# A change to a kernel

A Trainium2 kernel in raw Bass. Each change is traced through the code before it is run; then its result is given, and at the end why.

## The inputs

From the reference program:

~~~python
D_MODEL = 1024
BATCH = 1
SEQ = 1024
DEPTH = 1
DEC_BATCH = 8
DEC_SEQ = 8
PAST_LEN = 2048
PAGE_SIZE = 128
HEAD_DIM = 64
A_WIDTH = D_MODEL // 2
N_HEADS_A = A_WIDTH // HEAD_DIM
IDX_HEADS = 4
IDX_DIM = 64
IDX_SCALE = (IDX_HEADS * IDX_DIM) ** -0.5
ATT_SCALE = HEAD_DIM ** -0.5
TOPK_MAX = 256
Q_BLOCK = 128
REL_BUCKETS = 32
REL_MAX_DIST = 128
HEAD_B = 64
B_WIDTH = D_MODEL // 2
N_HEADS_B = B_WIDTH // HEAD_B
D_DECAY = 64
D_AAA = 64
D_GATE = 128
GN_EPS = 64e-5
D_FF = 4 * D_MODEL
RMS_EPS = 1e-6
RWKV_SPLIT = (B_WIDTH, D_DECAY, B_WIDTH, B_WIDTH, D_AAA, D_GATE)
RWKV_COLS = 3 * B_WIDTH + D_DECAY + D_AAA + D_GATE
RWKV_OFF = 3 * A_WIDTH + IDX_HEADS * IDX_DIM + IDX_DIM + IDX_HEADS
SPLIT_SIZES = (A_WIDTH, A_WIDTH, A_WIDTH, IDX_HEADS * IDX_DIM, IDX_DIM, IDX_HEADS, RWKV_COLS, D_MODEL, D_MODEL)
N_COLS = RWKV_OFF + RWKV_COLS + 2 * D_MODEL
kernel_name = 'hybrid_dsa_rwkv7_gated_step'
~~~

The reference program's inputs, by name, type and shape:

~~~text
x_prompt: float32 [1, 1024, 1024]
x_sample: float32 [8, 8, 1024]
cache_k: float32 [160, 128, 8, 64]
cache_v: float32 [160, 128, 8, 64]
cache_idx_k: float32 [160, 128, 64]
state_wkv: float32 [8, 8, 64, 64]
state_shift: float32 [8, 1024]
page_table: int32 [8, 16]
rel_bias: float32 [32, 8]
norm_mix: float32 [1024]
w_in: float32 [1024, 5700]
rwkv_mu: float32 [1792]
rwkv_w0: float32 [512]
rwkv_w2: float32 [64, 512]
rwkv_a0: float32 [512]
rwkv_a2: float32 [64, 512]
rwkv_g2: float32 [128, 512]
rwkv_k_k: float32 [512]
rwkv_k_a: float32 [512]
rwkv_r_k: float32 [8, 64]
rwkv_ln_w: float32 [512]
rwkv_ln_b: float32 [512]
w_branch_a: float32 [512, 1024]
w_branch_b: float32 [512, 1024]
w_out: float32 [1024, 1024]
norm_mlp: float32 [1024]
w_mlp_in: float32 [1024, 4096]
w_mlp_out: float32 [4096, 1024]
norm_final: float32 [1024]
~~~

## The kernel

This version passes the check below. Parts that the changes do not touch are left out, as marked.

~~~python
import itertools
from contextlib import ExitStack
import concourse.bass as bass
import numpy as np
from concourse import mybir
F32 = mybir.dt.float32
BF16 = mybir.dt.bfloat16
I32 = mybir.dt.int32
ALU = mybir.AluOpType
ACT = mybir.ActivationFunctionType
AX = mybir.AxisListType
ds = bass.ds
# ... lines 13 to 34 left out
class Prog:
# ... lines 36 to 46 left out
    def ps(self, name, shape, stack):
        return stack.enter_context(self.nc.psum_tensor(self._name(name), shape, F32))
# ... lines 49 to 70 left out
class Chain:
    def __init__(self, eng, sem):
        self.eng, self.sem, self.n, self.seen = eng, sem, 0, 0
    def mark(self, ins):
        self.n += 1
        ins.then_inc(self.sem, 1)
# ... lines 77 to 80 left out
    def done(self, ins):
        self.mark(ins)
        self.wait()
    def restart(self):
        assert self.seen == self.n, "wait before the loop, and at the end of its body"
# ... lines 86 to 121 left out
def load_and_norm(nc, p, x_prompt, x_sample, state_shift, gain, w_in):
# ... lines 123 to 127 left out
    xt = p.sb("xT", [128, 2, KO, 128], stack=own)
# ... lines 129 to 131 left out
    const_made, neg_made, g_in, eps_set, squared, rooted, chain, scaled, h_turned, h_kept, x_turned, x_kept = (p.sem("ln_" + n) for n in (
# ... lines 133 to 137 left out
    with own, nc.Block() as block:
        @block.sync
        def _(sp):
            for n in range(NI):
                if n >= RING:
                    sp.wait_ge(scaled, n - RING + 1)
                    sp.wait_ge(x_turned, n - RING + 1)
# ... lines 145 to 149 left out
            sp.wait_ge(x_turned, NI - RING + 1)
# ... lines 151 to 166 left out
        def _(pe):
            def turn_h(n):
                pe.wait_ge(scaled, n + 1)
                if n >= 2:
                    pe.wait_ge(h_kept, 2 * n - 2)
# ... lines 172 to 175 left out
            def turn_x(n):
                r = W[n] if n < NI else TS + NB
                pe.wait_ge(x_in[n % RING], 16 * (n // RING + 1) + (16 if n == NI else 0))
                if n >= 2:
                    pe.wait_ge(x_kept, 2 * n - 2)
# ... lines 181 to 183 left out
                ins.then_inc(x_turned, 1)
# ... lines 185 to 189 left out
        def _(act):
# ... lines 191 to 196 left out
            def keep_x(n):
                act.wait_ge(x_turned, n + 1)
                if n >= 2:
                    act.wait_ge(p.x_stored[n % 2], 16 * (n // 2))
                for half in range(2):
                    src = xp_[:, n % 2, half * 512:half * 512 + 512].rearrange("p (k t) -> p k t", k=4)
                    nc.scalar.copy(xt[:, n % 2, 4 * half:4 * half + 4, 0:W[n]], src[:, :, 0:W[n]]).then_inc(x_kept, 1)
                if n == NI:
                    src = xp_[:, n % 2, :].rearrange("p (k t) -> p k t", k=KO)[:, :, TS:TS + NB]
                    nc.scalar.copy(p.hT[:, :, NT:NTX], src).then_inc(x_kept, 1)
                act.wait_ge(x_kept, 2 * n + 2)
                act.dma_start(xt_d[:, :, n * 128:n * 128 + W[n]], xt[:, n % 2, :, 0:W[n]]).then_inc(p.x_stored[n % 2], 16)
# ... lines 209 to 217 left out
            act.wait_ge(x_kept, 2 * N + 1)
# ... lines 219 to 221 left out
        def _(dve):
# ... lines 223 to 231 left out
            def keep_h(n):
                dve.wait_ge(h_turned, n + 1)
                for half in range(2):
                    src = hp[:, n % 2, half * 512:half * 512 + 512].rearrange("p (k t) -> p k t", k=4)[:, :, 0:W[n]]
                    gains = g[:, 4 * half:4 * half + 4].rearrange("p (k o) -> p k o", o=1).to_broadcast([128, 4, W[n]])
                    V.tensor_tensor(p.hT[:, 4 * half:4 * half + 4, n * 128:n * 128 + W[n]], src, gains, ALU.mult)\
                        .then_inc(h_kept, 1)
# ... lines 239 to 244 left out
            dve.wait_ge(h_kept, 2 * N)
# ... lines 246 to 264 left out
def project_score_select(nc, p, w_in, rel_bias, one_hot, idxk_prompt, idxk_sample, cache_idx_k, page_table, shift_prompt,
# ... lines 266 to 299 left out
    B = p.ps("first_banks", [128, 8, 512], own)
# ... lines 301 to 306 left out
    S = {n: p.sem("ps_" + n) for n in names}
# ... lines 308 to 347 left out
    with own, nc.Block() as block:
        @block.sync
        def _(sp):
# ... lines 351 to 363 left out
            def once():
# ... lines 365 to 405 left out
                sp.dma_start(p.h_d.rearrange("k p t -> p k t"), p.hT[:, :, 0:NT]).then_inc(S["h_kept"], 16)
# ... lines 407 to 454 left out
            sp.wait_ge(S["h_kept"], 16)
# ... lines 456 to 613 left out
        def _(act):
            def keep():
                for n, (_, width, blk) in enumerate(blocks):
                    m_ = n - 5
                    for c, (t0, m) in enumerate(CHX):
# ... lines 619 to 631 left out
                        nc.scalar.copy(dst[:, t0:t0 + m], B[0:width, 6 + q % 2, 0:m]).then_inc(S["kept"], 1)
# ... lines 633 to 637 left out
            def keep_last():
                yield 10.5
                act.wait_ge(S["last_turned"], 1)
                nc.scalar.copy(last[:, :], B[0:1 + NB, 2:4, :].rearrange("p a c -> p (a c)")).then_inc(S["last_kept"], 1)
# ... lines 642 to 657 left out
            def keep_keys():
                for b in range(NB):
                    for half in range(2):
# ... lines 661 to 664 left out
                        nc.scalar.copy(kt[:, b % 2, half * 512:half * 512 + 512], B[:, half, :]).then_inc(S["kt_made"], 1)
# ... lines 666 to 672 left out
            def keep_pairs():
                for u in range(NPR):
                    for step in BY_ACT2:
                        for c in range(2):
# ... lines 677 to 686 left out
                            nc.scalar.copy(target(u, step, c), product(u, step, c)).then_inc(S["u_act"], 1)
# ... lines 688 to 702 left out
        def _(dve):
# ... lines 704 to 711 left out
            V.tensor_copy(rbb[:, :, :], rb[:, :].rearrange("p (h o) -> p h o", o=1).to_broadcast([BUCKETS, HA, 128]))\
# ... lines 713 to 724 left out
            for u, (i, h, c, n) in enumerate(units):
# ... lines 726 to 735 left out
                if h == IH - 1 and i < NI and c + n == (i + 1) * 128:
                    j, whole = SEARCHED.index(i), p.sc[:, S_OFF[i]:S_OFF[i] + (i + 1) * 128]
                    dve.wait_ge(S["added"], u + 1)
                    ch.mark(V.tensor_reduce(p.lo[:, j:j + 1], whole, AX.X, ALU.min))
# ... lines 740 to 743 left out
            for b in range(NB):
# ... lines 745 to 751 left out
                wt = qws[:, s, 32:64].rearrange("p (o c) -> p o c", o=1).to_broadcast([128, NPG // 2, 32])
# ... lines 753 to 766 left out
            ch.mark(V.tensor_reduce(p.lo[0:TS, j:j + 1], p.ss[0:TS, :], AX.X, ALU.min))
# ... lines 768 to 777 left out
            def rounds():
                for r in range(ROUNDS):
# ... lines 780 to 789 left out
                    ch.mark(V.tensor_scalar(up[:, :], cnt[:, :], float(TOPK), None, ALU.is_ge))
                    ch.done(V.tensor_scalar(down[:, :], cnt[:, :], float(TOPK), None, ALU.is_lt))
                    ch.mark(V.copy_predicated(p.lo[:, :], up[:, :], mid[:, :]))
                    ch.done(V.copy_predicated(p.hi[:, :], down[:, :], mid[:, :]))
            def finish():
                at = SELECT + ROUND * ROUNDS
                yield at
                for i in range(NI):
                    if i not in SEARCHED:
                        if i:
                            ch.mark(V.memset(p.mask[:, M_OFF[i]:M_OFF[i] + i * 128], 0.0))
                        ch.mark(V.tensor_copy(p.mask[:, M_OFF[i] + i * 128:M_OFF[i + 1]], p.neg_p[:, :]))
                for q, (j, m, x) in enumerate(tiles[-1:] + tiles[:-1]):
# ... lines 803 to 808 left out
                    ch.mark(V.scalar_tensor_tensor(out=t, in0=x, scalar=p.lo[0:m, j:j + 1], in1=a,
# ... lines 810 to 812 left out
                    ch.done(V.tensor_tensor_scan(r, t, zeros[0:m, 0:1].to_broadcast([m, n]), 0.0, ALU.add, ALU.add))
# ... lines 814 to 826 left out
            def add_pairs():
                for u in range(NPR):
                    for step in BY_DVE2:
                        for c in range(2):
# ... lines 831 to 833 left out
                            to = target(u, step, c)
                            V.tensor_tensor(to, to, product(u, step, c), ALU.add).then_inc(S["u_dve"], 1)
# ... lines 836 to 850 left out
            def weight_sums():
                for u in range(NPR):
# ... lines 853 to 858 left out
                    ch.mark(V.tensor_tensor(s2, s1, a11, ALU.subtract))
# ... lines 860 to 867 left out
SERIES, LV = 3, 2
def rwkv_constants():
# ... lines 870 to 878 left out
    eye = np.eye(128, dtype=np.float32)
    parts = {"tri": np.concatenate([half(strict), half(incl)] * 2, 1),
             "tri_s": np.concatenate([(a * same)[:, :TS] for a in (strict, incl, strict, incl)], 1),
             "within": quad(np.concatenate([strict.T[0:32, 0:32] * (s_ // 8 == t_ // 8)[0:32, 0:32],
                                            strict[0:32, 0:32] * (s_ // 8 == t_ // 8)[0:32, 0:32]], 1)),
             "lev": np.concatenate([quad(m[0:32, 0:32]) for m in lev[3:5]], 1), "eye32": quad(eye[0:32, 0:32]),
             "eye64": half(eye),
             "lev_s": np.concatenate([m[:, 0:TS] for m in lev[0:3]], 1), "lev0_T": lev[0].T[:, 0:TS].copy()}
# ... lines 887 to 904 left out
def rwkv(nc, p, a, wkv_prompt, wkv_sample, const_d):
# ... lines 906 to 911 left out
    def const(n):
        return cst[:, at[n][0]:at[n][1]]
# ... lines 914 to 932 left out
    xx = sb("X_XT_by_quads", [128, 2, 2, 8, 32])
    x, xt = xx[:, :, 0, :, :], xx[:, :, 1, :, :]
# ... lines 935 to 938 left out
    ent = wax[:, 1, 0, :, :].rearrange("p j c -> p (j c)").rearrange("p (a n c) -> p a n c", a=2, n=8)
    carried = sb("carry_and_gain_of_chunk", [128, 2, 8, 64])
    mi, nf = carried[:, 0, :, :], carried[:, 1, :, :]
    pm = carried[:, 0, :, :].rearrange("p n c -> p (n c)").rearrange("p (a n c) -> p a n c", a=2, n=8)
# ... lines 943 to 952 left out
    sg_ = xx.rearrange("p a b n c -> p (a b n c)")[0:TS, 0:1024].rearrange("p (h c) -> p h c", h=2)
    uvm = wax.rearrange("p a g j c -> p (a g j c)")[0:TS, :].rearrange("p (a h c) -> p a h c", a=2, h=2)
    eps_gn, warm = sb("eps_gn", [128, 1]), sb("sigmoid_of_eps", [128, HP])
    hc, gw = gate_sides(p)
    gr = sb("gate_rows", [128, 2, 384])
    B = p.ps("rwkv_banks", [128, 8, 512], own)
    GB, FB, SB, WXB, EB, TB, YB = 0, 1, 2, 3, 4, 6, 7
    AB, IB, SA = (2, 4, 2, 4), (7, 5), (3, 5)
    MADE = 2 + 2 * SERIES + 2 * LV + 2
    NU = 2 * KO * len(CH)
# ... lines 963 to 969 stand in the diff
             "pool", "dve", "gate_made", "gate_kept", "next_rows", "next_pages")
    S = {n: p.sem("rw_" + n) for n in names}
    gate_w, h_in = p.w_ready[0:2], p.w_ready[2:4]
    before = [16 * sum(len(parts) for parts, _, _ in projection_blocks(w_in)[0:DIRECT][n::W_SLOTS]) for n in range(W_SLOTS)]
    gate_out = [p.sem(f"rw_gate_out{b}") for b in range(2)]
    WHOLE = {"pe_za": (1, 2, 3), "pe_zb": (4, 5, 3), "pe_ss": (7, 1, 2), "gn_mean": (FB, YB, EB), "gn_var": (FB, YB, EB),
             "pe_g": (SB, WXB, 5), "pe_bon": ()}
    HS = [slice(64 * h, 64 * h + 64) for h in range(2)]
    Q = [slice(32 * q, 32 * q + 32) for q in range(4)]
    CROSS = ((0, 0), (1, 1), (0, 1), (1, 0))
# ... lines 980 to 986 left out
    def hop_at(i, s):
        return T * i + SERIES_AT + 6.0 * s
# ... lines 989 to 1001 left out
    for i_ in range(HP):
        slots += [(T * i_ + x_, 2) for x_ in (1.5, 4.5)]
        slots += [(hop_at(i_, s) + x_, n) for s in range(SERIES + 1) for x_, n in ((0.5, 3), (3.5, 2))]
        slots += [(level_at(i_, l) + x_, n) for l in range(LV) for x_, n in ((0.5, 1), (2.5, 2), (4.5, 2), (6.5, 1))]
# ... lines 1006 to 1012 left out
        done = len(gate_keys)
# ... lines 1014 to 1020 left out
    with own, nc.Block() as block:
# ... lines 1022 to 1097 left out
        def _(pe):
            MM = nc.tensor.matmul
            def gates():
                for q, key in enumerate(gate_keys):
# ... lines 1102 to 1104 left out
                    if k_ == 0:
# ... lines 1106 to 1110 left out
                        if n >= late:
                            pe.wait_ge(S["rows_kept"], 2 * NI * HP)
                            pe.wait_ge(S["av_kept"], 4 * HP)
# ... lines 1114 to 1189 left out
            def by_quad(bank, o, left, right, quads=range(4)):
                for n in range(8):
                    for q in quads:
                        ins = MM(B[Q[q], bank, o + n * 32:o + n * 32 + 32], left(n, q), right(n, q), start=True, stop=True)
                return ins
            def of(t, L):
                return lambda n, q: t[Q[q], L, n, :]
            def diagonal(L):
                return lambda n, q: aa[Q[q], 8 * L + n, 0, 32 * (q % 2):32 * (q % 2) + 32]
            def unfold(i, L):
                pe.wait_ge(S["a_kept"], i * 8 + 4 * L + 4)
# ... lines 1201 to 1221 stand in the diff
                    pe.wait_ge(S["h_kept"], i * 4 + 2 + L + 1)
                else:
                    pe.wait_ge(S["x_kept"], i * 2 * LV + 2 * (l - 1) + L + 1)
# ... lines 1225 to 1231 stand in the diff
                for n in range(8):
                    for e in range(2):
                        ins = MM(B[Q[2 * e + 1], IB[L], n * 32:n * 32 + 32], aa[Q[2 * e], 8 * L + n, 0, 32:64],
                                 x[Q[2 * e], L, n, :], start=True, stop=True)
                ins.then_inc(S["p_made"], 1)
            def last_x(i, L):
                pe.wait_ge(S["xw_kept"], i * 16 + 2 * L + 2)
                for n in range(8):
                    for e in range(2):
                        ins = MM(B[Q[2 * e], IB[L], n * 32:n * 32 + 32], pm[Q[2 * e + 1], L, n, :],
                                 xt[Q[2 * e + 1], L, n, :], start=True, stop=True)
                ins.then_inc(S["x_made"], 1)
            def turn(i, t):
                kt, bt, ar = kts[i % 2], bts[i % 2], ars[i % 2]
                if t:
                    pe.wait_ge(S["rows_kept"], i * 2 * NI + 2 * t)
                    if t in (4, 6):
                        pe.wait_ge(S["av_kept"], i * 4 + (2 if t == 4 else 3))
                else:
                    pe.wait_ge(S["v_mixed"], i + 1)
# ... lines 1252 to 1258 left out
                ins.then_inc(S["turned"], 1)
            def weigh_values(i, g):
                pe.wait_ge(S["rows_kept"], i * 2 * NI + max(8, 4 * g + 4))
                if g:
                    pe.wait_ge(S["av_kept"], i * 4 + g)
# ... lines 1264 to 1268 left out
                ins.then_inc(S["av_made"], 1)
            def invert(i, g):
                pe.wait_ge(S["av_kept"], i * 4 + g + 1)
                if g:
                    pe.wait_ge(S["wx_kept"], i * 4 + g)
                if g % 2 == 0:
                    pe.wait_ge(S["xw_kept"], i * 16 + 3 * g + 10)
# ... lines 1276 to 1281 left out
                ins.then_inc(S["wx_made"], 1)
            def ends(i, g):
                pe.wait_ge(S["wx_kept"], i * 4 + g + 1)
                if g:
                    pe.wait_ge(S["y0_kept"], i * 4 + g)
                else:
                    pe.wait_ge(S["xw_kept"], i * 16 + 16)
# ... lines 1289 to 1330 left out
            def sample(i, step):
                kt, bt, ar = kts[i % 2], bts[i % 2], ars[i % 2]
                if step == 0:
                    pe.wait_ge(S["rows_kept"], i * 2 * NI + 2 * NI)
                    pe.wait_ge(S["av_kept"], i * 4 + 4)
# ... lines 1336 to 1338 left out
                    pe.wait_ge(S["wx_kept"], i * 4 + 4)
# ... lines 1340 to 1408 left out
            def rounds():
                for i in range(HP):
# ... lines 1411 to 1413 left out
                    for s in range(SERIES + 1):
                        for L in range(2):
                            yield hop_at(i, s) + 3.0 * L
# ... lines 1417 to 1420 left out
                        if s:
                            yield hop_at(i, s) + 3.2
                            turn(i, s - 1)
                    for l in range(LV):
# ... lines 1425 to 1480 left out
        def _(act):
# ... lines 1482 to 1507 left out
            def shifted(x_, to, mu):
                xs_, ts_ = (y_[:, TP:NT].rearrange("p (b t) -> p b t", b=NB) for y_ in (x_, to))
                nc.scalar.mul(to[:, 1:TP], x_[:, 0:TP - 1], mu).then_inc(S["shifted"], 1)
                nc.scalar.mul(ts_[:, :, 1:ST], xs_[:, :, 0:ST - 1], mu).then_inc(S["shifted"], 1)
                nc.scalar.mul(ts_[:, :, 0], x_[:, NT:NTX], mu).then_inc(S["shifted"], 1)
# ... lines 1513 to 1526 left out
            def keys():
                for i in range(HP):
                    yield prelude_at(i, 10.0, 0.5)
                    act.wait_ge(S["raw_k"], i * 16 + 16)
                    if i:
                        act.wait_ge(S["v_mixed"], i)
                    shifted(raw[1], c2, vec[:, i, 8:9])
# ... lines 1534 to 1536 left out
                    if i == 0:
                        yield prelude_at(i, 0.0, 3.8)
                        act.wait_ge(S["raw_r"], 16)
                        shifted(raw[0], c, vec[:, i, 7:8])
                    for c_, (t0, w) in enumerate(CH):
                        yield prelude_at(i, 25.0 + 0.7 * c_, 7.0 + 0.7 * c_)
                        act.wait_ge(S["pe_ss"], i * 3 + c_ + 1)
                        nc.scalar.copy(kn[:, t0:t0 + w], B[:, beside("pe_ss", i)[c_], 0:w]).then_inc(S["act_ss"], 1)
# ... lines 1545 to 1547 left out
                    if i:
                        yield prelude_at(i, 28.0)
                        act.wait_ge(S["raw_r"], i * 16 + 16)
                        shifted(raw[0], c, vec[:, i, 7:8])
# ... lines 1552 to 1564 left out
                    shifted(raw[2], c2, vec[:, i, 9:10])
            def normalise():
                for i in range(HP):
# ... lines 1568 to 1571 left out
                    for c_, (t0, w) in enumerate(CH):
                        yield norm_at(i, 14.0 + 0.7 * c_)
                        act.wait_ge(S["gn_var"], i * 3 + c_ + 1)
                        nc.scalar.copy(nrm[:, t0:t0 + w], B[:, beside("gn_var", i)[c_], 0:w]).then_inc(S["gn_kept"], 1)
# ... lines 1576 to 1579 left out
            def keep_rows(i, t):
                act.wait_ge(S["turned"], i * NI + t + 1)
                if t >= 4:
                    act.wait_ge(S["e_made"], i * 4 + t // 2 - 1)
                nc.scalar.copy(rows[:, t % 4, :, :].rearrange("p a c -> p (a c)"), B[:, TB, 0:384])\
                    .then_inc(S["rows_kept"], 1)
                if t >= 4:
                    act.wait_ge(S["wx_made"], i * 4 + t // 2 - 1)
                nc.scalar.copy(wa[:, (t // 2) % 2, 2 * (t % 2):2 * (t % 2) + 2, 64:128],
                               B[:, TB, 384:512].rearrange("p (h c) -> p h c", h=2)).then_inc(S["rows_kept"], 1)
            def keep_values(i, g):
                act.wait_ge(S["av_made"], i * 4 + g + 1)
                src = B[:, TB, 0:256].rearrange("p (j c) -> p j c", j=4)
# ... lines 1593 to 1599 stand in the diff
                    nc.scalar.copy(pm[Q[2 * e + 1], L, :, :],
                                   B[Q[2 * e + 1], IB[L], 0:256].rearrange("p (n c) -> p n c", n=8))\
                        .then_inc(S["xw_kept"], 1)
            def assemble(i, L):
                for q in range(4):
                    nc.scalar.copy(xw[Q[q], 8 * L:8 * L + 8, 32 * (q % 2):32 * (q % 2) + 32], xt[Q[q], L, :, :])\
                        .then_inc(S["xw_kept"], 1)
                act.wait_ge(S["x_made"], i * (2 * LV + 2) + 2 * LV + L + 1)
                for e in range(2):
                    nc.scalar.copy(xw[Q[2 * e], 8 * L:8 * L + 8, 32:64],
                                   B[Q[2 * e], IB[L], 0:256].rearrange("p (n c) -> p n c", n=8))\
                        .then_inc(S["xw_kept"], 1)
            def keep_inverted(i, g):
                act.wait_ge(S["wx_made"], i * 4 + g + 1)
                if g >= 2:
                    act.wait_ge(S["e_made"], i * 4 + g - 1)
                nc.scalar.copy(wx[:, g % 2, :, :].rearrange("p j c -> p (j c)"), B[:, WXB, :]).then_inc(S["wx_kept"], 1)
            def keep_y(i, g):
# ... lines 1618 to 1622 left out
                nc.scalar.copy(dst, src).then_inc(S["y0_kept"], 1)
            def rounds():
                for i in range(HP):
                    for s in range(SERIES):
                        for L in range(2):
                            if s != 1:
                                yield hop_at(i, s + 1) + 3.0 * L + 1.0
                                keep_hop(i, L, s)
                        yield hop_at(i, s + 1) + 4.2
                        keep_rows(i, s)
                    for l in range(LV):
# ... lines 1634 to 1662 left out
                    nc.scalar.copy(kbv[:, :, :].rearrange("p a c -> p (a c)"), B[0:TS, TB, 0:384]).then_inc(S["s_rows"], 1)
                    yield sample_at(i, 2) + 0.5
                    act.wait_ge(S["ss_turned"], i + 1)
                    nc.scalar.copy(sst[:, :, :].rearrange("p b v -> p (b v)"), B[:, TB, :]).then_inc(S["ss_kept"], 1)
# ... lines 1667 to 1670 left out
                    nc.scalar.copy(so[:, :], B[0:64, SB, 128:256]).then_inc(S["so_kept"], 1)
                    yield sample_at(i, 6) + 0.5
                    act.wait_ge(S["s_um"], i + 1)
                    nc.scalar.copy(us[:, :, :].rearrange("p h v -> p (h v)"), B[0:TS, 4, 256:384]).then_inc(S["s_uk"], 1)
                    yield sample_at(i, 7) + 1.0
                    act.wait_ge(S["s_ym"], i + 1)
                    nc.scalar.copy(y[:, TP:NT], B[:, 5, 0:TS]).then_inc(S["s_yk"], 1)
                    yield sample_at(i, 8) + 1.0
                    act.wait_ge(S["s_ot"], i + 1)
                    for b in range(2):
                        nc.scalar.copy(sn[:, 4 * b:4 * b + 4, :].rearrange("p b c -> p (b c)"), B[0:64, SA[b], :])\
# ... lines 1682 to 1687 left out
        def _(dve):
            V = nc.vector
            ch = Chain(dve, S["dve"])
            def mixed(x_, part, rest, parts):
                dve.wait_ge(S["shifted"], parts)
                ch.mark(V.tensor_scalar(x_[:, 0:1], x_[:, 0:1], rest, None, ALU.mult))
                return V.scalar_tensor_tensor(out=x_[:, 1:NT], in0=x_[:, 1:NT], scalar=rest, in1=part[:, 1:NT], op0=ALU.mult,
                                              op1=ALU.add)
            def invert_in_place(t, i, at_, sem):
                for n in range(4):
# ... lines 1698 to 1701 left out
                    ch.mark(V.reciprocal(cols, cols))
            def prelude():
                for i in range(HP):
# ... lines 1705 to 1716 left out
                    ch.done(V.tensor_tensor_scan(c[:, :], const("reset"), lw[:, :], 0.0, ALU.mult, ALU.add))
# ... lines 1718 to 1721 left out
                    ch.done(V.tensor_tensor(cp, cp, mm[:, :].rearrange("p (t o) -> p t o", o=1)
                                            .to_broadcast([128, NC, CK]), ALU.subtract))
                    ch.mark(V.tensor_tensor(fa[:, 0:NC - 1], cp[:, 0:NC - 1, CK - 1], mm[:, 1:NC], ALU.add))
                    ch.mark(V.tensor_copy(fa[:, NC - 1:NC], c[:, TP - 1:TP]))
                    ch.mark(V.tensor_copy(fa[:, NC:NC + NB], c[:, TP + ST - 1:NT:ST]))
# ... lines 1727 to 1746 left out
                    ch.mark(V.scalar_tensor_tensor(out=ar[:, 0, :], in0=kk[:, :], scalar=-1.0, in1=e2[:, :], op0=ALU.mult,
                                                   op1=ALU.mult))
                    yield prelude_at(i, 67.0)
                    ch.mark(V.tensor_tensor(ar[:, 1, :], r, e1[:, :], ALU.mult))
                    yield prelude_at(i, 70.0)
                    ch.mark(V.tensor_tensor(kt[:, :], kn[:, :], e3[:, :], ALU.mult))
# ... lines 1753 to 1758 left out
                    mixed(raw[2], c2, vs[:, 13:14], 9 * i + 9).then_inc(S["v_mixed"], 1)
                    ch.wait()
            def bonuses():
                for i in range(HP):
                    bon = bons[i % 2]
                    for c_, (t0, w) in enumerate(CH):
                        yield bonus_at(i, 1.0 + 0.7 * c_)
                        if c_ == 0:
                            dve.wait_ge(S["v_mixed"], i + 1)
# ... lines 1768 to 1770 left out
            def keep_products(i, g):
                dve.wait_ge(S["a_made"], i * 4 + g + 1)
                tri = const("tri").rearrange("p (o c) -> p o c", o=1).to_broadcast([128, 2, 256])
                for h in range(2):
                    V.tensor_tensor(aa[:, 4 * g + h:4 * g + 4:2, :, :].rearrange("p t a c -> p t (a c)"),
                                    B[:, AB[g] + h, :].rearrange("p (t c) -> p t c", t=2), tri, ALU.mult)\
                        .then_inc(S["a_kept"], 1)
            def each_chunk(m):
                return m.rearrange("p (o c) -> p o c", o=1).to_broadcast([128, 8, 32])
            def quads(b, o):
                return B[:, b, o:o + 256].rearrange("p (n c) -> p n c", n=8)
            def keep_unfolded(i, L):
                if L == 0 and i:
                    dve.wait_ge(S["e_made"], i * 4)
# ... lines 1785 to 1794 stand in the diff
                V.tensor_tensor(ent[:, L, :, :], ent[:, L, :, :], quads(IB[L], 256), ALU.add).then_inc(S["n_kept"], 1)
            def keep_p(i, L, l):
                dve.wait_ge(S["p_made"], i * MADE + 8 + 2 * l + L + 1)
                V.tensor_tensor(pm[:, L, :, :], quads(IB[L], 0), each_chunk(const("lev")[:, l * 32:l * 32 + 32]), ALU.mult)\
# ... lines 1799 to 1813 stand in the diff
                cs, to = slice(4 * g, 4 * g + 4), slice(4 * (g % 2), 4 * (g % 2) + 4)
                def bank(kind):
                    return B[:, EB:EB + 2, kind * 128:kind * 128 + 128].rearrange("p e (t c) -> p e t c", t=2)
                eye = const("eye64").rearrange("p (o u c) -> p o u c", o=1, u=1).to_broadcast([128, 2, 2, 64])
                fac = f[:, cs].rearrange("p (t e o) -> p e t o", t=2, o=1).to_broadcast([128, 2, 2, 64])
                tok, col = slice(g * 256, g * 256 + 256), slice((g % 2) * 256, (g % 2) * 256 + 256)
                V.tensor_tensor(nf[:, to, :].rearrange("p (t e) c -> p e t c", t=2), bank(2), fac, ALU.mult)\
                    .then_inc(S["nf_kept"], 1)
                V.tensor_tensor(mi[:, to, :].rearrange("p (t e) c -> p e t c", t=2), bank(0), eye, ALU.add)\
                    .then_inc(S["mi_kept"], 1)
                V.tensor_tensor(rp[:, col].rearrange("p (t e c) -> p e t c", t=2, e=2), bank(1),
# ... lines 1825 to 1840 left out
            def sample(i, step):
                f = fs[i % 2]
                batch = const("batch")[0:TS, :]
                def wide(n, l=0):
                    return const(n)[0:TS, l * TS:l * TS + TS].rearrange("p (o c) -> p o c", o=1)\
                        .to_broadcast([TS, 2, TS])
                eye = p.ident[0:TS, 0:TS].rearrange("p (o c) -> p o c", o=1).to_broadcast([TS, 2, TS])
                both = slice(SA[0], SA[1] + 1, 2)
                if step == 0:
                    dve.wait_ge(S["s_am"], i + 1)
                    tri = const("tri_s")[0:TS, :].rearrange("p (o c) -> p o c", o=1).to_broadcast([TS, 2, 4 * TS])
                    ch.mark(V.tensor_tensor(aas[:, :, :, :].rearrange("p h a c -> p h (a c)"), B[0:TS, both, 0:256], tri,
                                            ALU.mult))
                    ch.done(V.tensor_tensor(xss[:, :, 0, :], B[0:TS, both, 256:320], wide("lev_s"), ALU.mult))
                    ch.mark(V.tensor_tensor(xss[:, :, 1, :], aas[:, :, 0, :], wide("lev0_T"), ALU.mult))
                    ch.done(V.tensor_tensor(xss[:, :, 0, :], xss[:, :, 0, :], eye, ALU.add))
                    V.tensor_tensor(xss[:, :, 1, :], xss[:, :, 1, :], eye, ALU.add).then_inc(S["s_ak"], 1)
# ... lines 1858 to 1867 left out
                elif step == 5:
                    dve.wait_ge(S["s_gm"], i + 1)
                    for h in range(2):
                        ch.mark(V.tensor_tensor(sg_[:, h, :], B[0:TS, SA[h], :], batch, ALU.mult))
                    ch.wait()
                    for h in range(2):
                        ch.mark(V.tensor_reduce(gs[:, h, :], sg_[:, h, :].rearrange("p (b v) -> p v b", b=NB), AX.X,
# ... lines 1875 to 1880 left out
                    for h in range(2):
                        ch.mark(V.tensor_tensor(uvm[:, 1, h, :].rearrange("p (b v) -> p b v", b=NB), b3,
                                                kbv[:, 2, HS[h]].rearrange("p (o v) -> p o v", o=1)
                                                .to_broadcast([TS, NB, 64]), ALU.mult))
                elif step == 6:
                    b3 = batch.rearrange("p (b v) -> p b v", b=NB)
                    dve.wait_ge(S["s_uk"], i + 1)
                    for h in range(2):
                        ins = V.tensor_tensor(uvm[:, 0, h, :].rearrange("p (b v) -> p b v", b=NB), b3,
                                              us[:, h, :].rearrange("p (o v) -> p o v", o=1)
                                              .to_broadcast([TS, NB, 64]), ALU.mult)
                    ins.then_inc(S["s_uvm"], 1)
                elif step == 7:
# ... lines 1894 to 1897 left out
                    V.tensor_tensor(sst[:, :, :], sst[:, :, :], f[:, NC:NC + NB].rearrange("p (b o) -> p b o", o=1)
                                    .to_broadcast([128, NB, 64]), ALU.mult).then_inc(S["s_sk"], 1)
# ... lines 1900 to 1920 left out
                    for c_, (t0, w) in enumerate(CH):
                        yield norm_at(i, 33.0 + 0.7 * c_)
                        dve.wait_ge(S["pe_g"], i * 3 + c_ + 1)
                        V.tensor_tensor(y[:, t0:t0 + w], y[:, t0:t0 + w], B[:, beside("pe_g", i)[c_], 0:w], ALU.mult)\
                            .then_inc(S["round_made"], 1)
            def rounds():
                for i in range(HP):
                    for g in range(4):
                        yield T * i + 1.2 + 1.3 * g
                        keep_products(i, g)
                    for L in range(2):
# ... lines 1932 to 1939 stand in the diff
                            yield at_ + 1.0 + 2.0 * L
                            keep_p(i, L, l)
                        for L in range(2):
                            yield at_ + 5.0 + 2.0 * L
                            keep_x(i, L, l)
                    for g in range(4):
                        at_ = group_at(i, g)
                        if g:
                            yield at_ + 1.5
                            keep_state(i, 4 * g - 4)
# ... lines 1950 to 1980 left out
P_BEFORE = [sum(len(c) for c in P_CHUNKS[:t]) for t in range(NI + 1)]
P_STEP = [sum(s + 2 for s in range(t)) for t in range(NI + 1)]
def attention(nc, p, k_prompt, v_prompt, k_sample, v_sample, cache_k, cache_v, page_table):
# ... lines 1984 to 2012 left out
    L = p.ps("logits_ps", [128, 2, 512], own)
# ... lines 2014 to 2022 left out
    NTURN, NP, NCH = len(turns), len(turns) - 6, P_BEFORE[NI]
    names = ("bias_in", "near_in", "near_zero", "in_q", "in_k", "in_v", "scaled", "chunk_made", "chunk_kept", "kept", "mixed",
             "exped", "turned", "turn_kept", "diag", "out_made", "out_kept", "rows_out", "dve",
# ... lines 2026 to 2028 left out
    S = {n: p.sem("at_" + n) for n in names}
# ... lines 2030 to 2032 left out
    bank = {}
# ... lines 2034 to 2041 left out
    with own, nc.Block() as block:
        @block.sync
        def _(sp):
            pages = {}
            def prompt():
                for i in range(HP):
                    if i:
                        yield 2.11 * i - 0.5
                        sp.wait_ge(S["turned"], (i - 1) * NTURN + 3)
# ... lines 2051 to 2127 left out
        def _(pe):
# ... lines 2129 to 2138 left out
            def logits(G, n):
# ... lines 2140 to 2145 left out
                Q = i * NCH + P_BEFORE[t] + n
                if Q:
                    pe.wait_ge(S["chunk_kept"], 2 * Q)
# ... lines 2149 to 2151 left out
            def turn_probs(G, h, g):
                i, t = divmod(G, NI)
                pe.wait_ge(S["exped"], 2 * G + h + 1)
                to = take_turn(i, ("p", t, h, g))
                for j in range(4 * g, min(4 * g + 4, t + 1)):
                    ins = nc.tensor.transpose(to[:, (j % 4) * 128:(j % 4) * 128 + 128],
                                              lg[:, (2 * G + h) % 4, j * 128:j * 128 + 128], p.ident[:, :])
                ins.then_inc(S["turned"], 1)
# ... lines 2160 to 2174 left out
            def prompt():
                for i in range(HP):
                    for m, (name, rows) in enumerate((("v", v), ("k", k))):
                        for g in range(3):
# ... lines 2179 to 2181 left out
                            to = take_turn(i, (name, g))
                            for j in range(4 * g, min(4 * g + 4, NI + 1)):
                                w = 128 if j < NI else TS
                                ins = nc.tensor.transpose(to[0:w, (j % 4) * 128:(j % 4) * 128 + 128],
                                                          rows[:, j * 128:j * 128 + w], p.ident[:, :])
                            ins.then_inc(S["turned"], 1)
# ... lines 2188 to 2207 left out
            def turn_keys(b, j, c):
                J = b * NQ + j
# ... lines 2210 to 2213 left out
                to = take(("keys", J, c), S["kt_act" if c % 2 else "kt_dve"], 2 * J + c // 2 + 1)
# ... lines 2215 to 2218 left out
            def scores(b, j):
                J = b * NQ + j
# ... lines 2221 to 2224 left out
                to = take(("scores", b, j), S["masked"], J + 1)
# ... lines 2226 to 2228 left out
            def scores_new(b):
                if b == 0:
                    pe.wait_ge(S["new_k"], 16)
                to = take(("new", b), S["masked_new"], b + 1)
# ... lines 2233 to 2235 left out
            def turn_sample_probs(b, q_):
                pe.wait_ge(S["s_exped"], b + 1)
                to = take(("probs", b, q_), *((S["p_act"], 2 * b + q_ // 2 + 1) if q_ % 2 else
# ... lines 2239 to 2267 left out
            def new_values():
                yield 0.62
                pe.wait_ge(S["new_v"], 16)
                to = take("values", S["vn_made"], 1)
# ... lines 2272 to 2300 left out
        def _(act):
            act.dma_start(p.near[:, :, :], bass.AP(p.bias_d.tensor, 127, [[NW - 1, 128], [head, HA], [1, 256]]))\
                .then_inc(S["near_in"], 16)
            def keep_turned(i, key):
                n = i * NTURN + number[key]
                act.wait_ge(S["turned"], n + 1)
# ... lines 2307 to 2323 left out
                nc.scalar.copy(dst, src).then_inc(S["turn_kept"], 1)
# ... lines 2325 to 2354 left out
            def keep_keys():
                for J in range(NB * NQ):
                    b, j = divmod(J, NQ)
                    for c in (1, 3):
# ... lines 2359 to 2362 left out
                        nc.scalar.copy(ktb[:, J % 2, c, :], R[:, bank["keys", J, c], :]).then_inc(S["kt_act"], 1)
            def probs():
# ... lines 2365 to 2367 left out
                nc.scalar.copy(vn[0:TS, :], R[0:TS, bank["values"], :]).then_inc(S["vn_made"], 1)
# ... lines 2369 to 2388 left out
        def _(dve):
# ... lines 2390 to 2399 left out
            def keep_chunk(G, n, h):
# ... lines 2401 to 2403 left out
                Q = i * NCH + P_BEFORE[t] + n
                dve.wait_ge(S["chunk_made"], 2 * Q + h + 1)
                dve.wait_ge(S["mixed"], u + 1)
                if n == 0 and u >= 4:
                    i_, t_ = divmod(G - 2, NI)
                    dve.wait_ge(S["turned"], i_ * NTURN + number[("p", t_, h, (t_ + 4) // 4 - 1)] + 1)
# ... lines 2410 to 2422 left out
                dve.wait_ge(S["chunk_kept"], 2 * Q + h + 1)
# ... lines 2424 to 2472 left out
            def mask(b, j):
                J = b * NQ + j
# ... lines 2475 to 2534 left out
                        V.tensor_copy(p.att_t[HS[h], :, TP + b * ST:TP + b * ST + ST], src).then_inc(S["done"], 1)
# ... lines 2536 to 2538 left out
class Halves:
# ... lines 2540 to 2577 left out
        V = self.nc.vector
# ... lines 2579 to 2584 left out
    def multiply(self, pe, u, right, before=None):
# ... lines 2586 to 2616 left out
    def keep_by_act(self, act, u, rows, steps=BY_ACT):
        for step in steps:
            for c in range(2):
                self.nc.scalar.copy(self.target(step, rows, c), self.out(act, u, step, c)).then_inc(self.by_act, 1)
    def add_by_dve(self, dve, u, step, rows):
        for c in range(2):
# ... lines 2623 to 2625 left out
            to = self.target(step, rows, c)
            self.nc.vector.tensor_tensor(to, to, ps, ALU.add).then_inc(self.by_dve, 1)
# ... lines 2628 to 2881 left out
def norm_rows_out(nc, p, x, gain, y_prompt, y_sample):
# ... lines 2883 to 2889 left out
    gain_in, eps_set, turned, squared, rooted, chain, kept = (
        p.sem("yo_" + n) for n in ("gain_in", "eps_set", "turned", "squared", "rooted", "chain", "kept"))
# ... lines 2892 to 2896 left out
    with own, nc.Block() as block:
# ... lines 2898 to 2902 left out
        def _(pe):
            for n in range(N):
# ... lines 2905 to 2909 left out
                ins.then_inc(turned, 1)
        @block.scalar
        def _(act):
            def square(n):
                act.wait_ge(turned, n + 1)
# ... lines 2915 to 3016 left out
~~~

## The check

Each version is built for the chip and then run in the instruction-level simulator with its race detector on. The run must end, and the outputs must be finite and agree with the reference within bounds. A version can fail by a data race, a semaphore race, a deadlock, NaN or inf, wrong values, a read of memory that it has not written, or a refusal by the build. The simulator fills memory that was never written with NaN and refuses most reads of bytes that still belong to an earlier tile.

## Change 1, to the kernel above

~~~diff
--- before.py
+++ after.py
@@ -963,7 +963,7 @@
     names = ("raw_r", "raw_k", "raw_v", "state_in", "out_p", "out_s", "rw_out", "pe_za", "act_za", "pe_zb", "act_zb", "pe_g",
              "c_ready", "act_exp", "act_sq", "pe_ss", "act_ss", "act_nrm", "k_made", "pe_bon", "bon_done", "tilde",
              "round_made", "gn_mean", "gn_sub", "gn_sq", "gn_var", "gn_kept", "gn_root", "a_made", "a_kept", "n_kept", "h_kept", "p_made", "p_kept",
-             "x_made", "x_kept", "shifted", "v_mixed", "xw_kept", "turned", "rows_kept", "av_made", "av_kept", "wx_made", "wx_kept",
+             "x_made", "x_kept", "x_turned", "shifted", "v_mixed", "xw_kept", "turned", "rows_kept", "av_made", "av_kept", "wx_made", "wx_kept",
              "e_made", "rp_kept", "mi_kept", "nf_kept", "y0_kept", "s_made", "s_kept", "y1_made", "y1_kept", "so_made",
              "so_kept", "s_turned", "s_rows", "s_am", "s_ak", "s_pm", "s_pk", "s_xm", "s_xk", "ss_turned", "ss_kept", "s_gm",
              "s_gk", "s_um", "s_uk", "s_uvm", "s_sm", "s_ym", "s_yk", "s_ya", "s_sk", "s_ot", "s_ok", "once_in", "lora_in",
@@ -1201,21 +1201,19 @@
                 if i and L == 0:
                     pe.wait_ge(S["y1_kept"], i * 2)
                 eye = lambda n, q: const("eye32")[Q[q], :]
-                by_quad(IB[L], 0, diagonal(L), eye)
                 by_quad(IB[L], 256, eye, diagonal(L)).then_inc(S["p_made"], 1)
             def hop(i, L, s):
                 if s == 0:
                     pe.wait_ge(S["n_kept"], i * 4 + L + 1)
-                    by_quad(IB[L], 0, of(xt, L), of(x, L))
-                    ins = by_quad(IB[L], 256, of(x, L), of(xt, L))
+                    ins = by_quad(IB[L], 0, of(xt, L), of(x, L))
                 elif s == 1:
                     pe.wait_ge(S["h_kept"], i * 4 + L + 1)
+                    pe.wait_ge(S["x_turned"], i * 4 + L + 1)
                     by_quad(IB[L], 0, of(xt, L), of(x, L))
                     ins = by_quad(IB[L], 256, of(x, L), of(ent, L))
                 else:
                     pe.wait_ge(S["n_kept"], i * 4 + 2 + L + 1)
-                    by_quad(IB[L], 0, of(ent, L), of(pm, L))
-                    ins = by_quad(IB[L], 256, of(pm, L), of(ent, L))
+                    ins = by_quad(IB[L], 0, of(ent, L), of(pm, L))
                 ins.then_inc(S["p_made"], 1)
             def level_p(i, L, l):
                 if l == 0:
@@ -1225,7 +1223,8 @@
                 by_quad(IB[L], 0, diagonal(L), of(x, L)).then_inc(S["p_made"], 1)
             def level_x(i, L, l):
                 pe.wait_ge(S["p_kept"], i * 2 * LV + 2 * l + L + 1)
-                by_quad(IB[L], 0, of(xt, L), of(pm, L), range(0, 4, 1 if l < LV - 1 else 2))
+                if l == 0:
+                    pe.wait_ge(S["x_turned"], i * 4 + 2 + L + 1)
                 by_quad(IB[L], 256, of(pm, L), of(xt, L)).then_inc(S["x_made"], 1)
             def last_p(i, L):
                 pe.wait_ge(S["x_kept"], i * 2 * LV + 2 * (LV - 1) + L + 1)
@@ -1593,7 +1592,7 @@
                 nc.scalar.copy(wa[:, g % 2, :, 0:64], src).then_inc(S["av_kept"], 1)
             def keep_hop(i, L, s):
                 act.wait_ge(S["p_made"], i * MADE + 2 + 2 * s + L + 1)
-                nc.scalar.copy(xx[:, L, :, :, :].rearrange("p a n c -> p (a n c)"), B[:, IB[L], :]).then_inc(S["h_kept"], 1)
+                nc.scalar.copy(x[:, L, :, :].rearrange("p n c -> p (n c)"), B[:, IB[L], 0:256]).then_inc(S["h_kept"], 1)
             def keep_last_p(i, L):
                 act.wait_ge(S["p_made"], i * MADE + MADE - 2 + L + 1)
                 for e in range(2):
@@ -1785,10 +1784,13 @@
                     dve.wait_ge(S["s_sm"], i)
                     dve.wait_ge(S["s_made"], i * (NC - 1))
                 dve.wait_ge(S["p_made"], i * MADE + L + 1)
-                within = const("within").rearrange("p (a o c) -> p a o c", a=2, o=1).to_broadcast([128, 2, 8, 32])
-                ch.done(V.tensor_tensor(xx[:, L, :, :, :], B[:, IB[L], :].rearrange("p (a n c) -> p a n c", a=2, n=8), within,
-                                        ALU.mult))
+                ch.done(V.tensor_tensor(xt[:, L, :, :], quads(IB[L], 256), each_chunk(const("within")[:, 32:64]), ALU.mult))
+                ch.mark(V.transpose(x[:, L, :, :].rearrange("p n c -> p (n c)"), xt[:, L, :, :].rearrange("p n c -> p (n c)")))
                 V.tensor_tensor(ent[:, L, :, :], xt[:, L, :, :], each_chunk(const("eye32")), ALU.add).then_inc(S["n_kept"], 1)
+            def turn_hop(i, L, s):
+                dve.wait_ge(S["h_kept"], i * 4 + s + L + 1)
+                V.transpose(xt[:, L, :, :].rearrange("p n c -> p (n c)"), x[:, L, :, :].rearrange("p n c -> p (n c)"))\
+                    .then_inc(S["x_turned"], 1)
             def keep_fourth(i, L):
                 dve.wait_ge(S["p_made"], i * MADE + 4 + L + 1)
                 ch.done(V.tensor_tensor(pm[:, L, :, :], quads(IB[L], 0), each_chunk(const("eye32")), ALU.add))
@@ -1799,15 +1801,9 @@
                     .then_inc(S["p_kept"], 1)
             def keep_x(i, L, l):
                 dve.wait_ge(S["x_made"], i * (2 * LV + 2) + 2 * l + L + 1)
-                if l < LV - 1:
-                    to = xx[:, L, :, :, :].rearrange("p a n c -> p (a n c)")
-                    V.tensor_tensor(to, to, B[:, IB[L], :], ALU.add).then_inc(S["x_kept"], 1)
-                else:
-                    for e in range(2):
-                        q = Q[2 * e]
-                        ch.mark(V.tensor_tensor(x[q, L, :, :], x[q, L, :, :],
-                                                B[q, IB[L], 0:256].rearrange("p (n c) -> p n c", n=8), ALU.add))
-                    V.tensor_tensor(xt[:, L, :, :], xt[:, L, :, :], quads(IB[L], 256), ALU.add).then_inc(S["x_kept"], 1)
+                ch.done(V.tensor_tensor(xt[:, L, :, :], xt[:, L, :, :], quads(IB[L], 256), ALU.add))
+                V.transpose(x[:, L, :, :].rearrange("p n c -> p (n c)"), xt[:, L, :, :].rearrange("p n c -> p (n c)"))\
+                    .then_inc(S["x_kept"], 1)
             def keep_ends(i, g):
                 f, ar = fs[i % 2], ars[i % 2]
                 dve.wait_ge(S["e_made"], i * 4 + g + 1)
@@ -1932,8 +1928,14 @@
                         yield hop_at(i, 0) + 3.0 * L + 1.0
                         keep_unfolded(i, L)
                     for L in range(2):
+                        yield hop_at(i, 1) + 3.0 * L + 1.3
+                        turn_hop(i, L, 0)
+                    for L in range(2):
                         yield hop_at(i, 2) + 3.0 * L + 1.0
                         keep_fourth(i, L)
+                    for L in range(2):
+                        yield hop_at(i, 3) + 3.0 * L + 1.3
+                        turn_hop(i, L, 2)
                     for l in range(LV):
                         at_ = level_at(i, l)
                         for L in range(2):
~~~

### Trace

1. Hunks in order.
- `names` gains "x_turned", so one more semaphore in `rwkv`.
- `unfold` drops the product into columns 0:256 of bank `IB[L]` (7 or 5) and keeps 256:512, with one `p_made` increment.
- `hop` s=0 and s=2 drop the 256 half. s=1 adds a wait on `x_turned`.
- `level_x` drops the 0:256 product and adds a wait on `x_turned` at l=0.
- `keep_hop` (ScalarE) copies only 0:256, into `x`.
- `keep_unfolded` masks 256:512 into `xt`, transposes into `x`, then forms `ent`. New `turn_hop` transposes `x` to `xt`.
- `keep_x` adds into `xt` and transposes into `x` at every level.
- The DVE `rounds` calls `turn_hop` for s=0 and s=2.

2. Counts of `p_made`. `unfold` still increments once per L (2), three hops give 6, two levels give 4, and `last_p` gives 2. That is 14, and `MADE = 2 + 2 * SERIES + 2 * LV + 2` = 14. No wait on `p_made` changes its target.

3. Counts of `h_kept` and `x_turned` per i. `keep_hop` runs for s=0 and s=2, so `h_kept` goes 1, 2 (s=0) and 3, 4 (s=2). `turn_hop` waits `i * 4 + s + L + 1`: 1, 2 for s=0 and 3, 4 for s=2. For i=2 these are 9, 10, 11, 12. `x_turned` gets the same four increments. `hop` s=1 waits `i * 4 + L + 1` (1, 2), and `level_x` l=0 waits `i * 4 + 2 + L + 1` (3, 4). One DVE queue increments it in that order, and `x_turned` is never cleared in the printed lines. The numbers agree for the last trip as well.

4. Algebra of unfold. The removed half gave diag.T times the mask `strict.T`; the kept half gives diag times `strict`. The factor `s_ // 8 == t_ // 8` is symmetric, so the old `x` was block by block the transpose of `xt`. `const("within")[:, 32:64]` is the second mask, and the old view with a=2 over 8 chunks of 32 confirms a width of 64. `each_chunk` broadcasts it to [128, 8, 32], the shape of `quads(IB[L], 256)`. Values match.

5. The transpose. `x[:, L]` and `xt[:, L]` are each 256 contiguous columns over 128 partitions. The Trainium skill says the DVE transpose turns independent 32x32 blocks, SBUF to SBUF, both dims multiples of 32. That is exactly a turn of each [Q[q], n] block. A full 128-wide transpose would be wrong here, and blockwise is what the code needs. Whether the builder takes this element size is in no printed line; the skill does not forbid it.

6. Hops. s=0: `xt.T @ x` is X squared in `x`, and its turn equals the dropped `x.T @ xt`. s=1 reads `xt`, `x` and `ent`, and keeps both halves, which `keep_fourth` reads. s=2: `ent.T @ pm`, whose transpose is `pm.T @ ent`, the dropped half. Correct.

7. Levels. The dropped `xt.T @ pm` is the transpose of `pm.T @ xt`, so turning the updated `xt` gives the old updated `x`. At l=1 the old code updated only quads 0 and 2 of `x`. Now all four are updated; `last_p` reads `x[Q[2 * e]]` only, and `last_x` and `assemble` read `xt`. No reader meets a difference.

8. Question: does PE in hop s=0 read `x` before the transpose has landed? The `n_kept` increment is on the following `ent` instruction, and the transpose is only `ch.mark`. VectorE is a strict FIFO, and the skill has the next op start only after the pipe empties. The warning there concerns a later DVE op reading the result; `ent` reads `xt`, closed by `ch.done`, and not `x`. The old `keep_x` published its marked `x` writes through a later `then_inc(S["x_kept"], 1)`, the same order of completion, and `last_p` relied on it. The later increment therefore covers the transpose.

9. `turn_hop` s=0 against others. It writes `xt` after `h_kept`, which follows hop 0's `p_made`, so PE has finished reading `xt`. The DVE reads of `xt` by `ent` and by the transpose precede `n_kept`, hop 0, `p_made`, `h_kept`. It reads `x`, and ScalarE rewrites `x` only after hop 2's `p_made`; hop 1 waited `x_turned`, so the read precedes the rewrite.

10. `turn_hop` s=2. Hop 1 was the last reader of the old `xt`, and hop 2 reads only `ent` and `pm`. `level_p` l=0 reads `x` concurrently with the turn, both reads. `keep_x` l=0 reads the `xt` written by the turn: `x_turned`, `level_x`, `x_made`, wait on DVE. The same-engine read after write is closed by that loop.

11. `keep_x`. `ch.done` separates the `xt` add from the transpose. Writing `x` at l=0 must follow `level_p` reading it: that product's `p_made` was waited in `keep_p`. The next `level_p` waits `x_kept`, now on the transpose, so both arrays are ready.

12. Next i. `keep_unfolded` at L=0 waits `e_made` at i*4; with `ends` g=0 behind `xw_kept` of i*16+16, ScalarE's reads of `xt` and PE's reads of `x` are over. `sg_` aliases all 1024 columns of `xx`, but its users in `sample` step 5 are DVE writes and reads, and the waits at the top (`s_sm`, `s_made`) stand. The transpose comes after a `ch.done`, which drains marked readers.

13. PSUM banks. Only matmuls and reads were removed. Hop 0 writes 0:256 after `n_kept`, so DVE has left the bank. Hop 1 keeps `h_kept`, so ScalarE has left it. `turn_hop` touches no PSUM. No reader remains for the unwritten 0:256 after `unfold`: `keep_unfolded` reads 256 on, and hop 0 rewrites 0:256 before `keep_hop`.

14. Deadlock. With steps of 6.0, ScalarE's s=0 copies stand at 7 and 10, the turns at 7.3 and 10.3, hop 1 at 12 and 15. For s=2: copies 19 and 22, turns 19.3 and 22.3, then the levels. Every new edge goes forward in planned time, and in the DVE generator the turns precede `keep_p`. The definitions of `level_at` and the merging of generators are left out, but `level_x` follows `keep_p`, which follows the turns in the queue. No cycle appears.

15. Semaphore budget. There are 256 per core; `rwkv` names about 90. How `p.sem` frees them is left out, so the total cannot be formed. One more is a small growth.

16. Forecast: the change looks sound. The riskiest access is PE reading `x` in hop 0 after the unwaited transpose, closed by `.then_inc(S["n_kept"], 1)` on the later instruction of the same FIFO. Residual risks are the transpose's operand rules in the builder and the semaphore total.

Verdict before the run: it passes the check (chance of passing: 84 in 100).

### Result

The version passed the check. It also gave the right result on a Trainium2 chip.

## Why change 1 passed

A near version failed with a data race:

~~~text
PsumBankConflict: PSUM bank conflict (core 0): DVE READ(rwkv_banks) and the earlier Activation READ(rwkv_banks) both use PSUM bank 7, partitions 0-31, and nothing orders them: the earlier instruction is Activation instruction #438 and engine DVE is only synchronized with Activation instructions through #434.
Prior Instruction I-11773 : ACT TensorCopy wait:S[rw_p_made]>=3 out=[dt.float32@X_XT_by_quads_set:[[1024, 128], [1, 256]]] in=[dt.float32@rwkv_banks_set+3584:[[4096, 128], [1, 256]]]  update:S[rw_h_kept]++1
[cut]
~~~

From that version to this one:

~~~diff
--- before.py
+++ after.py
@@ -1789,6 +1789,7 @@
                 V.tensor_tensor(ent[:, L, :, :], xt[:, L, :, :], each_chunk(const("eye32")), ALU.add).then_inc(S["n_kept"], 1)
             def turn_hop(i, L, s):
-                dve.wait_ge(S["p_made"], i * MADE + 2 + 2 * s + L + 1)
-                V.transpose(xt[:, L, :, :].rearrange("p n c -> p (n c)"), B[:, IB[L], 0:256]).then_inc(S["x_turned"], 1)
+                dve.wait_ge(S["h_kept"], i * 4 + s + L + 1)
+                V.transpose(xt[:, L, :, :].rearrange("p n c -> p (n c)"), x[:, L, :, :].rearrange("p n c -> p (n c)"))\
+                    .then_inc(S["x_turned"], 1)
             def keep_fourth(i, L):
                 dve.wait_ge(S["p_made"], i * MADE + 4 + L + 1)
@@ -1928,5 +1929,5 @@
                         keep_unfolded(i, L)
                     for L in range(2):
-                        yield hop_at(i, 1) + 3.0 * L + 1.0
+                        yield hop_at(i, 1) + 3.0 * L + 1.3
                         turn_hop(i, L, 0)
                     for L in range(2):
@@ -1934,5 +1935,5 @@
                         keep_fourth(i, L)
                     for L in range(2):
-                        yield hop_at(i, 3) + 3.0 * L + 1.0
+                        yield hop_at(i, 3) + 3.0 * L + 1.3
                         turn_hop(i, L, 2)
                     for l in range(LV):
~~~

The easiest place to break is the turned copy of a hop's product. `keep_hop` on ScalarE already reads `B[:, IB[L], 0:256]`, and the turn is wanted right after the same `p_made` increment. In the near version `turn_hop` waited on that same `p_made` count and read the same bank on VectorE.

The message names the pair's bank, 7, which is `IB[0]`. The Activation copy waits `rw_p_made` >= 3, which is 0 * 14 + 2 + 0 + 0 + 1, and starts at 3584 = 7 * 512. The DVE read is likely `turn_hop(0, 0, 0)`; its instruction is cut off. Both accesses are reads, and the rule still applies: the PSUM page forbids two engines in one bank and quadrant at once, reads against reads included.

In the passing version, `dve.wait_ge(S["h_kept"], i * 4 + s + L + 1)` puts the turn after the ScalarE copy, and the transpose takes `x` from SBUF, so VectorE does not touch the bank in this step. The wait also orders the read of `x` after its write. PE is held until the turned `xt` has landed by `pe.wait_ge(S["x_turned"], i * 4 + L + 1)` in `hop` s=1, and `i * 4 + 2 + L + 1` in `level_x` at l=0.

The trace in hindsight. The forecast was right. Steps 3, 9 and 13 decided it: the `h_kept` and `x_turned` counts run 1 to 4 per `i`, and "`turn_hop` touches no PSUM" is what separates this version from the near one. Step 13 did not spell out that a PSUM source would have met ScalarE's read.

Step 8 is false in "the next op start only after the pipe empties": the VectorE page adds that a next op that is not held starts earlier. Its cover for `x` by the later `n_kept` increment was thus argued from queue order and old code; the simulator and the chip run met no fault there.

The result settles that the build takes the fp32 transpose and one more semaphore. Steps 14 and 15 rested partly on left-out lines.

To carry over. When a change gives a second engine its own copy of a matmul result, check whether it reads the PSUM bank beside the first reader under the same semaphore count. Two reads of one bank and quadrant by different engines need an order, or the second must read the SBUF copy after a wait on its writer.
